# A change to a kernel

A Trainium2 kernel in raw Bass. Each change is traced through the code before it is run; then its result is given, and at the end why.

## The inputs

From the reference program:

~~~python
D_MODEL = 1024
BATCH = 1
SEQ = 256
DEPTH = 2
PLE_DIM = 256
GRID_W = 64
NA_HEADS = 8
NA_HEAD_DIM = 64
NA_ROWS = 8
NA_COLS = 16
NA_BAND = 2 * NA_COLS
NA_NCB = GRID_W // NA_COLS
NA_WIDTH = NA_HEADS * NA_HEAD_DIM
MLA_HEADS = 8
MLA_NOPE = 64
MLA_ROPE = 32
MLA_V = 64
MLA_Q_LORA = 768
MLA_KV_LORA = 256
MLA_WIDTH = MLA_HEADS * MLA_V
ROPE_THETA = 10000.0
Q_BLOCK = 128
N_IN = 3 * NA_WIDTH + MLA_Q_LORA + MLA_KV_LORA + MLA_ROPE + 2 * D_MODEL
D_FF = 2816
N_EXPERTS = 8
TOP_K = 2
D_FF_EXPERT = 3584
N_DENSE = (DEPTH + 1) // 2
N_MOE = DEPTH // 2
DEEPNORM_ALPHA = (2 * DEPTH) ** 0.25
DEEPNORM_BETA = (8 * DEPTH) ** -0.25
LN_EPS = 1e-5
RMS_EPS = 1e-6
MASK_VALUE = -1e30
DEPTH_2 = 1
HEAD_DIM = 64
N_HEADS_A = 4
N_HEADS_C = 4
N_HEADS_D = 4
CONV_CH = 4 * HEAD_DIM
CONV_K = 3
MIX_WIDTH = (N_HEADS_A + N_HEADS_C + N_HEADS_D) * HEAD_DIM + CONV_CH
N_GROUPS = MIX_WIDTH // HEAD_DIM
BLOCK = 128
CMP_LEN = 32
CMP_STRIDE = 16
CMP_HIDDEN = 256
SEL_BLOCK = 64
N_SELECT = 16
def setup_inputs(seed=0):
    out = dict(first_inputs(seed))
    for name, value in second_inputs(seed + 1).items():
        if name != "x":
            out[name + "_2"] = value
    return out
def setup_inputs(seed=0):
    import zlib
    import numpy as np
    out = dict(_drawn_inputs(seed))
    spreads = {}
    factors = {'b_gate': 8.0,
     'q_norm_g': 8.0,
     'w_uq': 2.714,
     'kv_norm_g': 8.0,
     'na_rpb': 8.0,
     'moe_b_router': 3.648,
     'b_gate_2': 8.0,
     'g_q_nsa_2': 8.0,
     'g_k_cmp_2': 8.0,
     'g_k_slc_2': 8.0,
     'g_k_win_2': 8.0,
     'pe_k_cmp_2': 7.783,
     'g_q_dil_2': 8.0,
     'g_k_dil_2': 8.0,
     'g_out_2': 3.729,
     'g_ffn_2': 4.663}
    for name, (base, spread) in spreads.items():
        noise = np.random.default_rng([zlib.crc32(name.encode()), seed]).standard_normal(out[name].shape)
        drawn = base * np.exp(spread * noise) if base else spread * noise
        out[name] = jnp.asarray(drawn.astype(out[name].dtype))
    for name, factor in factors.items():
        out[name] = (out[name] * factor).astype(out[name].dtype)
    return out
~~~

## The kernel

This version passes the check below. Parts that the changes do not touch are left out, as marked.

~~~python
from contextlib import ExitStack
import numpy as np
import concourse.bass as bass
from concourse import mybir
from concourse.alu_op_type import AluOpType as ALU
F32 = mybir.dt.float32
F32R = mybir.dt.float32r
I32 = mybir.dt.int32
U32 = mybir.dt.uint32
ACT = mybir.ActivationFunctionType
AX_X = mybir.AxisListType.X
P = 128
SEQ = 256
QT = SEQ // P
D = 1024
DT = D // P
# ... lines 17 to 61 left out
SLOTS, SLOT = 7, 4096
RING = SLOTS - 2
# ... lines 64 to 93 left out
SHORTS = 6
# ... lines 95 to 112 left out
    out, at = {}, 0
# ... lines 114 to 176 left out
def build(nc, t):
    with ExitStack() as ctx:
        base_of = {}
        def sb(name, shape, dt=F32):
            base_of[name] = -(-nc.sbuf_base // 32) * 32
            return ctx.enter_context(nc.sbuf_tensor(name, shape, dt))
        def parts(name, of, shape, first=0):
            return nc.alloc_sbuf_tensor_at(name, shape, F32R, offset=base_of[of] + 4 * first)
        def sem(name):
            return ctx.enter_context(nc.semaphore(name))
        ring = sb("weight_ring", [P, SLOTS, SLOT])
# ... lines 188 to 211 left out
        def tiles(ap, n):
            return ap.rearrange("p (t s) -> p t s", t=n)
        def const(name):
            return consts[:, slice(*CONST_AT[name])]
        def param(name):
            return params[:, slice(*PARAM_AT[name])]
        ring_lo = [parts(f"weights_rest{i}", "weight_ring", [P, SLOT], SLOT * i) for i in range(SLOTS)]
# ... lines 219 to 225 left out
        merged_parts = [parts("merged_short", "arena_mla", [P, DT, SEQ]), parts("merged_rest", "arena_mla", [P, DT, SEQ], 2048)]
        gates = [work, z]
        q_nope, q_rope, k_nope, k_rope = cut(arena_mla, [NOPE_TILES * SEQ, ROPE_TILES * SEQ, NOPE_TILES * SEQ, SEQ])
        q_nope, q_rope, k_nope = tiles(q_nope, NOPE_TILES), tiles(q_rope, ROPE_TILES), tiles(k_nope, NOPE_TILES)
        o_na, o_mla = [tiles(a, 4) for a in cut(arena_o, [1024, 1024])]
# ... lines 231 to 237 stand in the diff
        ff_silu = arena_mla[:, 2048:3072].rearrange("p (b s) -> p b s", b=2)
        assert base_of["arena_o"] == base_of["work"] + 5 * 4 * DT * SEQ
        ff_x_both = parts("ffn_in_both", "work", [P, 6, DT * SEQ])[:, 0:6:5, :]
        ff_up = std[:, :, :].rearrange("p t s -> p (t s)")
        ff_x = [tiles(ff_x_both[:, i, :], DT) for i in range(2)]
        ff_h = [parts("ffn_hidden_short", "arena_mla", [P, 4, 2, SEQ]), parts("ffn_hidden_rest", "probs", [P, 4, 2, SEQ])]
        assert base_of["probsT"] == base_of["probs"] + 4 * QT * 2 * SEQ
        ff_w = [parts(f"ffn_weights_short{b}", "arena_gate", [P, 2048], 2048 * (1 - b)) for b in range(2)]
        x_tok = arena_bias[:, 0:2048].rearrange("p (t d) -> p t d", t=QT)
        GROUP_W = 4 * CAP
        x_hi = parts("tokens_short", "arena_mla", [P, DT, CAP])
        x_lo = parts("tokens_rest", "arena_mla", [P, DT, CAP], DT * CAP)
        h_hi = parts("hidden_short", "arena_gate", [P, 2, 4, CAP])
        h_lo = parts("hidden_rest", "arena_gate", [P, 2, 4, CAP], 2 * GROUP_W)
# ... lines 252 to 255 left out
        shorts = [parts(f"expert_short{i}", of, [P, 2048], first) for i, (of, first) in enumerate(
# ... lines 257 to 306 left out
        act_ps = [ctx.enter_context(nc.psum_tensor(f"act_ps{i}", [P, 512], F32)) for i in range(2)]
# ... lines 308 to 320 left out
        act_tile_ready, act_tile_done = sem("act_tile_ready"), sem("act_tile_done")
# ... lines 322 to 345 left out
        scores_ready, max_ready, exp_done = sem("scores_ready"), sem("max_ready"), sem("exp_done")
        probs_ready, probsT_ready, probsT_copied = sem("probs_ready"), sem("probsT_ready"), sem("probsT_copied")
        pv_ready, out_copied = sem("pv_ready"), sem("out_copied")
        routed, exp_gap, sel_ready, overflow_ready = sem("routed"), sem("exp_gap"), sem("sel_ready"), sem("overflow_ready")
        moe_here = [sem(f"moe_here{i}") for i in range(SLOTS)]
# ... lines 351 to 357 stand in the diff
        heads_short, heads_split = sem("heads_short"), sem("heads_split")
        heads_w_short, heads_w_split = sem("heads_w_short"), sem("heads_w_split")
        last_y, last_scattered, turn_added = [sem(f"last_y{i}") for i in range(2)], sem("last_scattered"), sem("turn_added")
        y_weighed, place_moved = sem("y_weighed"), sem("place_moved")
        moe_x_short, moe_x_ready = sem("moe_x_short"), sem("moe_x_ready")
# ... lines 363 to 473 left out
        for at, (dmas, what) in enumerate(plan):
# ... lines 475 to 566 left out
        layer_pairs, hybrid_pairs = layer_jobs // 2, hybrid_jobs // 2
        block = ctx.enter_context(nc.Block())
        @block.sync
        def _(sp):
# ... lines 571 to 579 left out
            def load_experts(turn):
# ... lines 581 to 587 left out
                def rest(e):
# ... lines 589 to 628 left out
        def _(pool):
            def load_bias(l):
                pool.dma_start(arena_bias[:, :], t["na_rpb"][l]).then_inc(bias_loaded, 16)
            def mask_bias(l):
                pool.wait_ge(bias_loaded, 16 * (l + 1))
                mask = const("na_mask").unsqueeze(1).to_broadcast([P, BIAS_ROWS, GRID_W])
                for h in range(NA_H):
                    nc.gpsimd.tensor_tensor(na_bias[:, h], na_bias[:, h], mask, ALU.add).then_inc(bias_masked, 1)
# ... lines 637 to 676 left out
            pool.wait_ge(act_tile_done, x_tok_at)
# ... lines 678 to 683 left out
            pool.dma_start(first_rows[0:CAP, :], rows_in[0:CAP, :]).then_inc(first_rows_here, 16)
# ... lines 685 to 698 left out
            pool.wait_ge(act_tile_done, tiles_before[first_in2][0] + 2)
# ... lines 700 to 706 left out
            pool.wait_ge(act_tile_done, conv_inputs - 1)
# ... lines 708 to 717 left out
            pool.wait_ge(act_tile_done, conv_inputs)
            nc.gpsimd.tensor_tensor(grp[:, 2:4, :], conv, cvb, ALU.mult).then_inc(conv_done, 1)
        @block.tensor
        def _(pe):
# ... lines 722 to 728 left out
            def act_bank():
                i = n.a
                n.a += 1
                if i >= 2:
                    pe.wait_ge(act_tile_done, i - 1)
                return act_ps[i % 2]
# ... lines 735 to 748 left out
            def feature_tiles(what, w, rhs, tile=P, after=None):
                for j in range(w.shape[2] // tile):
                    out = act_bank() if what == "A" else dve_bank()
                    m = product(out[0:tile, 0:SEQ], cols(w, j * tile, (j + 1) * tile), rhs, after=after if j == 0 else None)
                    m.then_inc(act_tile_ready if what == "A" else dve_tile_ready, 1)
# ... lines 754 to 757 left out
            def norm_sum(matrix, src, after=None):
                product(act_bank()[:, 0:SEQ], [matrix] * len(src), src, after=after).then_inc(act_tile_ready, 1)
# ... lines 760 to 770 left out
            def attention(first, pairs, fill, turns=None):
                def scores(p):
# ... lines 773 to 785 left out
                    for i in range(QT):
                        tok = slice(i * P, (i + 1) * P)
                        for j, bank in zip(two, score_ps):
                            if j["rope"]:
                                q, k = j["rope"]
                                m = nc.tensor.matmul(bank[:, i * SEQ:(i + 1) * SEQ], q[:, tok], k, start=False, stop=True,
                                                     skip_group_check=True)
# ... lines 793 to 812 left out
                def values(p):
# ... lines 814 to 818 left out
                    for i in range(tiles_k):
                        skip = i * P if two[0]["causal"] else 0
                        for b, j in enumerate(two):
                            m = nc.tensor.matmul(out_ps[j["at"], p % 2 * SEQ + skip:(p % 2 + 1) * SEQ], j["v"][i], probsT[0:ks, b, i, 0:SEQ - skip],
                                                 start=i == 0, stop=two[0]["causal"] or i == tiles_k - 1, skip_group_check=skip > 0)
                    m.then_inc(pv_ready, 1)
                for p in range(pairs + 2 if turns else 0):
# ... lines 826 to 832 left out
                    if p <= pairs:
                        fill(p)
                for p in range(0 if turns else pairs + 1):
# ... lines 836 to 841 left out
                    fill(p)
                    if p:
                        values(first + p - 1)
            def split_product(out, w, at, x_parts, first_k=0):
                short, rest = w
                steps = short.shape[1]
                for k in range(steps):
                    for i, (a, x_part) in enumerate(((short, 0), (short, 1), (rest, 0))):
# ... lines 850 to 855 stand in the diff
                    turned_residual(b, alpha_ident)
            def turned_residual(b, ident):
                for j in range(4):
                    nc.tensor.matmul(acc_ps[b][:, j * P:(j + 1) * P], x[:, b % 2 * 4 + j, b // 2 * P:(b // 2 + 1) * P],
                                     ident, start=j == 0, stop=False, skip_group_check=True)
            def merged_rows(l, after):
                for u in range(4):
                    block, c, _ = layer_units(l)[u]
                    pe.wait_ge(*layer_unit_split(l, u))
                    short, rest = tiles(ff_w[u % 2][:, :], 4), tiles(ring_lo[block % RING][:, c * 2048:(c + 1) * 2048], 4)
                    for i in range(QT):
                        for k in range(4):
                            if u < 2 and i == 0:
                                pe.wait_ge(*after(4 * c + k))
                            for p, (a, w) in enumerate(((0, short), (1, short), (0, rest))):
                                m = nc.tensor.matmul(acc_ps[2 * i + u // 2][:, :], merged_parts[a][:, 4 * c + k, i * P:(i + 1) * P], w[:, k, :],
                                                     start=False, stop=(c == 1 and k == 3 and p == 2), skip_group_check=True)
# ... lines 873 to 876 left out
            def ple_rows(l, after, beside=None):
                for i in range(4, 8):
                    block, c, _ = layer_units(l)[i]
                    pe.wait_ge(*layer_unit_split(l, i))
                    short, rest = tiles(ff_w[i % 2][:, :], 4), tiles(ring_lo[block % RING][:, c * 2048:(c + 1) * 2048], 4)
                    if c == 0:
                        banks = [act_bank(), act_bank()]
                    for r, bank in enumerate(banks):
# ... lines 885 to 890 left out
                        if c:
                            m.then_inc(act_tile_ready, 1)
# ... lines 893 to 897 left out
            def turn_x(l):
                for i in range(QT):
                    for half in range(2):
# ... lines 901 to 903 left out
                        m.then_inc(act_tile_ready, 1)
            def half_terms(bank, w, at, k):
                short, rest = w
# ... lines 907 to 909 left out
                m = nc.tensor.matmul(tiles(bank[:, :], 2), short[:, k, at], both, start=k == 0, stop=True,
                                     skip_group_check=k > 0)
# ... lines 912 to 914 left out
            def first_gate_tiles(w, after):
# ... lines 916 to 918 left out
                for k in range(DT):
                    pe.wait_ge(*after(k))
                    for j, bank in enumerate(banks):
                        m = half_terms(bank, w, slice(j * P, (j + 1) * P), k)
                        if k == DT - 1:
                            m.then_inc(act_tile_ready, 1)
            def swiglu(f_tiles, after):
                units = ffn_units(f_tiles, n)
                for u, (kind, block, c, pair, _) in enumerate(units):
                    pe.wait_ge(ffn_w_split, n.unit + u + 1)
                    half = slice(c * 2048, (c + 1) * 2048)
                    short, rest = ff_w[u % 2][:, :], ring_lo[block % RING][:, half]
                    if kind == "w2":
                        pe.wait_ge(ffn_h_ready, n.pair + pair + 1)
                        short, rest = tiles(short, 2), tiles(rest, 2)
                        for b in range(4):
                            r, half = slice(b // 2 * P, (b // 2 + 1) * P), slice(b % 2 * 512, (b % 2 + 1) * 512)
                            for k in range(2):
                                for i, (w, h) in enumerate(((short, 0), (short, 1), (rest, 0))):
                                    m = nc.tensor.matmul(acc_ps[b][:, :], ff_h[h][:, pair % 4, k, r], w[:, k, half],
                                                         start=(pair == k == i == 0 and not after), stop=(2 * pair + k == f_tiles - 1 and i == 2),
                                                         skip_group_check=True)
# ... lines 941 to 944 left out
                    else:
                        short, rest = tiles(short, DT), tiles(rest, DT)
# ... lines 947 to 950 left out
                        for j in range(2):
# ... lines 952 to 955 left out
                            m.then_inc(act_tile_ready if kind == "w1" else dve_tile_ready, 1)
# ... lines 957 to 959 left out
            def experts(turn):
# ... lines 961 to 966 left out
                def up(it, kind, g, c):
# ... lines 968 to 975 left out
                    short, rest = tiles(shorts[u % SHORTS][:, :], 4), tiles(ring_lo[slot][:, half], 4)
# ... lines 977 to 987 left out
                def down(it, g, c):
# ... lines 989 to 995 left out
                    short, rest = tiles(shorts[u % SHORTS][:, :], 2), tiles(ring_lo[slot][:, half], 2)
# ... lines 997 to 1029 left out
                else:
                    pe.wait_ge(first_rows_here, 16)
                    tokens(0, first_rows)
                    pe.wait_ge(act_tile_done, n.a)
# ... lines 1034 to 1050 left out
                for columns in range(2):
                    done = 0
                    for c in range(2):
# ... lines 1054 to 1057 left out
                        short, rest = tiles(shorts[u % SHORTS][:, :], 2), tiles(ring_lo[slot][:, half], 2)
# ... lines 1059 to 1077 left out
            for l in range(LAYERS):
# ... lines 1079 to 1090 left out
                for i in range(-LAT_UNITS if l else 0, 0):
                    w = in_weights(i)
                    for j in range(2):
                        split_product(dve_bank()[:, 0:SEQ], w, slice(j * P, (j + 1) * P), in_x).then_inc(dve_tile_ready, 1)
                if l:
                    n.block += 2
                for i in range(4):
                    w = in_weights(i)
                    for j in range(2):
                        bank = act_bank() if i < 2 else dve_bank()
                        split_product(bank[:, 0:SEQ], w, slice(j * P, (j + 1) * P), in_x)\
                            .then_inc(act_tile_ready if i < 2 else dve_tile_ready, 1)
# ... lines 1103 to 1111 left out
                for c in range(2):
                    short, rest = in_weights(4 + c)
                    for i in range(QT):
# ... lines 1115 to 1118 left out
                        if c:
                            m.then_inc(act_tile_ready, 1)
# ... lines 1121 to 1125 left out
                for i in (6, 7, 8):
                    w = in_weights(i)
                    for j in range(2):
                        split_product(act_bank()[:, 0:SEQ], w, slice(j * P, (j + 1) * P), lat_x).then_inc(act_tile_ready, 1)
                w = in_weights(9)
                n.block += 3
                for j in range(NOPE_TILES):
                    split_product(dve_bank()[:, 0:SEQ], w, slice(j * P, (j + 1) * P), lat_x, first_k=QLT).then_inc(dve_tile_ready, 1)
                pe.wait_ge(act_tile_done, queries_turned)
                nc.tensor.matmul(dve_bank()[:, :], const("turn"), q_rope, start=True, stop=True).then_inc(dve_tile_ready, 1)
                for i in range(QT):
                    bank = act_bank()
                    for k in range(KVLT):
                        for p, (a, part) in enumerate(((w[0], 0), (w[0], 1), (w[1], 0))):
                            m = nc.tensor.matmul(bank[:, :], lat_x[part][:, QLT + k, i * P:(i + 1) * P], a[:, k, D // 2:D],
                                                 start=(k == p == 0), stop=(k == KVLT - 1 and p == 2))
                    m.then_inc(act_tile_ready, 1)
# ... lines 1143 to 1145 left out
                def heads_tiles(o, j0, j1):
                    for j in range(j0, j1):
                        product(dve_bank()[:, 0:SEQ], cols(heads_w[-1], j * P, (j + 1) * P), k_tiles(o, 4)).then_inc(dve_tile_ready, 1)
                def beside_pair(p):
# ... lines 1150 to 1156 stand in the diff
                        pe.wait_ge(out_copied, layer_pairs * l + NA_H // 2)
                        heads_tiles(o_na, 0, 1)
                        pe.wait_ge(probsT_copied, layer_jobs * (l + 1))
                        heads_tiles(o_na, 1, 2)
                assert layer_turn_ps[l][1] is dve_ps[(n.d + 1) % 2]
                attention(layer_pairs * l, layer_pairs, beside_pair, layer_turn_ps[l])
# ... lines 1163 to 1166 left out
                for j in range(DT):
                    bank, at = dve_bank(), slice(j * P, (j + 1) * P)
                    for k in range(4):
                        if j == 0 and k % 2 == 0:
                            pe.wait_ge(heads_w_split, 2 * l + k // 2 + 1)
                        short = tiles(in_w[k // 2][:, :], 2)[:, k % 2, at]
                        for i, (w, o) in enumerate(((short, 0), (short, 1), (heads_rest[:, k, at], 0))):
# ... lines 1174 to 1180 left out
                def embedding(j0, j1):
                    for j in range(j0, j1):
                        half = slice(j // 2 * 512, (j // 2 + 1) * 512)
                        product(act_bank()[:, :], token_tiles(p_l, j % 2, 2), [w_ple[:, k, half] for k in range(2)])\
                            .then_inc(act_tile_ready, 1)
# ... lines 1186 to 1189 left out
                if l == 0:
# ... lines 1191 to 1193 left out
                    pe.wait_ge(act_tile_done, n.a)
# ... lines 1195 to 1206 left out
                        nc.tensor.matmul(bank[:, 0:8], const("before"), sel[:, 0, 0:EXPERTS], start=True, stop=True)
# ... lines 1208 to 1223 left out
            def two_tiles(bank, lhs, ready, after=None):
                for j in range(2):
                    m = product(bank[:, j * SEQ:(j + 1) * SEQ], [a[:, j * P:(j + 1) * P] for a in lhs], zs, after=None if j else after)
                m.then_inc(ready, 1)
            def token_major(rhs, width):
# ... lines 1229 to 1231 left out
                m.then_inc(act_tile_ready, 1)
            def head_mean_of(squares, count, ready=None):
                bank = act_bank()
                if ready:
                    pe.wait_ge(*ready)
                nc.tensor.matmul(bank[:, 0:count], const("head_mean"), squares, start=True, stop=True)\
                    .then_inc(act_tile_ready, 1)
# ... lines 1239 to 1247 left out
            def split_tiles(u):
# ... lines 1249 to 1251 left out
                m.then_inc(act_tile_ready, 1)
            def split_rows(u):
# ... lines 1254 to 1259 left out
                m.then_inc(act_tile_ready, 1)
# ... lines 1261 to 1263 left out
            product(act_bank()[:, 0:SEQ], two_columns("kca"), zs).then_inc(act_tile_ready, 1)
# ... lines 1265 to 1269 left out
            def stick_scores():
                pe.wait_ge(act_tile_done, conv_inputs - 3)
# ... lines 1272 to 1302 left out
            def compress():
# ... lines 1304 to 1306 left out
                for k in range(16):
                    if k == STICK_FILL:
                        yield
                    for at, bank, win, w in zip(hid_at, banks, (win_k, win_v), (w_k, w_v)):
                        m = nc.tensor.matmul(bank[at, 0:CMP_HID], win[:, k, :], w[:, k, :], start=k == 0, stop=k == 15)
                        if k == 15:
                            m.then_inc(act_tile_ready, 1)
            def turn_hidden():
                pe.wait_ge(act_tile_done, n.a)
                for at in hid_at:
# ... lines 1317 to 1320 left out
                    m.then_inc(act_tile_ready, 1)
            def compressed():
                w2_k, w2_v = [tiles(a, 2) for a in cut(arena_bias[:, CONST2_N:CONST2_N + 6 * HD], [4 * HD, 2 * HD])]
                pe.wait_ge(act_tile_done, n.a)
                bank = act_bank()
                product(bank[:, 0:N_CMP], k_tiles(w2_k, 2), [hid[:, i, :] for i in range(2)])
                product(bank[0:N_CMP, HD:2 * HD], [hid[:, 2 + i, :] for i in range(2)], k_tiles(w2_v, 2)).then_inc(act_tile_ready, 1)
            mix_w = []
            def mix(group, js):
# ... lines 1330 to 1333 left out
                for j in js:
                    for i in range(2):
# ... lines 1336 to 1338 left out
                        m = nc.tensor.matmul(mix_ps[j // 2][:, j % 2 * SEQ:(j % 2 + 1) * SEQ], mix_w[j // 4][:, k, j % 4 * P:(j % 4 + 1) * P],
                                             work[:, k, :], start=first and i == 0 and j % 2 == 0, stop=last and i == 1,
                                             skip_group_check=True)
                    if last and j % 2:
                        m.then_inc(mix_ready, 1)
            def split_mix(group, js, u):
# ... lines 1345 to 1348 left out
                short, rest = tiles(mix_w_parts[u], 4), tiles(ring_lo[block % RING][:, c * 2048:(c + 1) * 2048], 4)
                for j in js:
                    for i in range(2):
                        for p, (w, part) in enumerate(((short, 0), (short, 1), (rest, 0))):
                            m = nc.tensor.matmul(mix_ps[j // 2][:, j % 2 * SEQ:(j % 2 + 1) * SEQ],
                                                 w[:, 2 * group + i - 4 * c, j % 4 * P:(j % 4 + 1) * P], mix_x[group][part][:, i, :],
                                                 start=first and i == p == 0 and j % 2 == 0, stop=last and i == 1 and p == 2,
                                                 skip_group_check=True)
# ... lines 1357 to 1408 left out
        def _(act):
            n = Counts()
            def ready():
                i = n.a
                n.a += 1
                act.wait_ge(act_tile_ready, i + 1)
                return act_ps[i % 2]
            def read(out, func, rows=slice(0, P), width=SEQ, **kw):
                bank = ready()
                nc.scalar.activation(out, bank[rows, 0:width], func, **kw).then_inc(act_tile_done, 1)
# ... lines 1419 to 1422 left out
            def inverse_root_of_sum(two, scale, eps, done):
                read(two[:, 0, :], ACT.Ln, bias=const(eps), scale=scale)
                act.wait_ge(act_tile_done, n.a)
# ... lines 1426 to 1433 left out
            def normed_x(l, which, j, banks):
# ... lines 1435 to 1437 left out
                nc.scalar.activation(x[:, j, :], banks[j // 2][:, j % 2 * SEQ:(j % 2 + 1) * SEQ], ACT.Identity,
                                     bias=param(f"ln{which}_b")[:, at], scale=param(f"ln{which}_g")[:, at]).then_inc(x_ready, 1)
            def inverse_root(out, **kw):
                read(out, ACT.Ln, bias=const("rms_eps")[kw.get("rows", slice(0, P)), :], **kw)
            def attention(first, pairs, fill, between=None, turns=None):
                def exp(a):
                    j = jobs[a]
                    act.wait_ge(max_ready, a + 1)
                    if j["kind"] == "mla" and a >= 2:
                        act.wait_ge(probsT_ready, a - 1)
                    for i in range(QT):
                        ks = width_of(j, i)
                        src = (score_ps[a % 2][:, i * SEQ:(i + 1) * SEQ] if j["kind"] == "mla"
                               else probs[:, a % 2, i, 0:ks])
                        m = nc.scalar.activation(probs[:, a % 2, i, 0:ks], src, ACT.Exp, bias=neg_max[:, a % 2, i:i + 1],
                                                 scale=j["slope"] or 1.0, accum_out=sums[:, a % 2, i:i + 1])
                    m.then_inc(exp_done, 1)
                def copy(a):
                    j = jobs[a]
                    act.wait_ge(probsT_ready, a + 1)
                    if a >= 2:
                        act.wait_ge(pv_ready, a // 2)
                    ks, width = min(P, j["keys"]), sum(SEEN) if j["causal"] else len(j["v"]) * SEQ
                    nc.scalar.activation(probsT[0:ks, a % 2, :, :].rearrange("p t s -> p (t s)")[:, 0:width],
                                         (turns[a % 2] if turns else turn_ps)[0:ks, 0:width], ACT.Copy).then_inc(probsT_copied, 1)
                for p in range(pairs + 1):
                    at = 2 * (first + p)
                    if p:
                        copy(at - 2)
                        if between:
                            between(p, 0)
                        copy(at - 1)
                        if between:
                            between(p, 1)
                    if p < pairs:
                        exp(at)
                        exp(at + 1)
                        fill(p)
            def swiglu(units, clear=False):
                for kind, _, _, pair, _ in units:
# ... lines 1478 to 1480 left out
                    act.wait_ge(act_tile_done, n.a)
# ... lines 1482 to 1501 left out
            def experts(turn):
                base = EXPERTS * turn
                def silu(it, g):
                    act.wait_ge(moe_unit_done, it * UNITS + (moe_unit_of("w1", g, 1) + 1))
                    nc.scalar.activation(moe_h[0:CAP, :], act_ps[0][0:CAP, 0:GROUP_W], ACT.Silu).then_inc(moe_silu_done, 1)
# ... lines 1507 to 1510 left out
                def one(it, e, last):
                    nc.scalar.activation(silu_table[:, 0:1], const("one"), ACT.Silu)
                    for u in range(UNITS):
# ... lines 1514 to 1536 left out
                        ahead = u + SHORTS
# ... lines 1538 to 1565 left out
            for l in range(LAYERS):
# ... lines 1567 to 1571 left out
                for j in range(4):
                    read(q_na[:, j, :], ACT.Copy, scale=HD ** -0.5)
# ... lines 1574 to 1585 left out
                for i in range(QT):
                    read(v_na[:, i, :], ACT.Copy, width=512)
                in_short(7)
                for i in range(ROPE_TILES):
                    read(q_rope[:, i, :], ACT.Copy, scale=MLA_QK ** -0.5)
                in_short(8)
                for j in range(NOPE_TILES):
                    read(q_nope[:, j, :], ACT.Copy, scale=MLA_QK ** -0.5)
                    if j % 2:
                        in_short(9 + j // 2)
                for i in range(QT):
                    read(v_mla[:, i, :], ACT.Copy, width=512)
# ... lines 1598 to 1604 stand in the diff
                            if s % 2 == 0:
                                act.wait_ge(*weights_landed(block))
                            nc.scalar.activation(tiles(in_w[p % 2][:, :], DT)[:, :, at], tiles(ring[:, block % RING, half], DT)[:, :, at],
                                                 ACT.Copy).then_inc(gate_w_short, 1)
                attention(layer_pairs * l, layer_pairs, gate_tiles, turns=layer_turn_ps[l])
                act.wait_ge(act_tile_done, n.a)
                for g in gates:
# ... lines 1612 to 1625 left out
                act.wait_ge(pv_ready, layer_pairs * (l + 1))
# ... lines 1627 to 1629 left out
                def embedding(*js):
                    for j in js:
                        read(embedded[j % 2][:, j // 2 * 512:(j // 2 + 1) * 512], ACT.Copy, width=512)
# ... lines 1633 to 1653 left out
                else:
# ... lines 1655 to 1659 left out
                    act.wait_ge(act_tile_done, n.a)
# ... lines 1661 to 1695 left out
            def rooted(a, done):
                act.wait_ge(act_tile_done, n.a)
# ... lines 1698 to 1723 left out
            def stick_logs(pair):
# ... lines 1725 to 1732 left out
                nc.scalar.activation(to, to, ACT.Ln, bias=const("one")).then_inc(stick_log, 1)
# ... lines 1734 to 1746 left out
            def side(p):
# ... lines 1748 to 1751 left out
                elif p == 1:
                    act.wait_ge(act_tile_done, n.a)
# ... lines 1754 to 1764 left out
                elif p == 3:
# ... lines 1766 to 1768 left out
                    nc.scalar.activation(gu[:, :, 2:2 + SEQ], tiles(bank[:, :], 2), ACT.Copy).then_inc(act_tile_done, 1)
# ... lines 1770 to 1776 left out
                elif p == 5:
# ... lines 1778 to 1782 left out
                    nc.scalar.activation(v_cmp[0:N_CMP, :], bank[0:N_CMP, HD:2 * HD], ACT.Copy).then_inc(act_tile_done, 1)
                    act.wait_ge(act_tile_done, n.a)
# ... lines 1785 to 1795 left out
                elif p == 7:
                    act.wait_ge(out_copied, LAYERS * layer_pairs + 6)
# ... lines 1798 to 1805 left out
            act.wait_ge(out_copied, LAYERS * layer_pairs + hybrid_pairs)
# ... lines 1807 to 1828 left out
        def _(dve):
            n = Counts()
            V = nc.vector
            def ready():
                i = n.d
                n.d += 1
                dve.wait_ge(dve_tile_ready, i + 1)
                return dve_ps[i % 2]
# ... lines 1837 to 1840 left out
            def copy(out, rows=slice(0, P), width=SEQ):
                V.tensor_copy(out, ready()[rows, 0:width]).then_inc(dve_tile_done, 1)
# ... lines 1843 to 1854 left out
            def second_norm(l, summed, order=range(4)):
                for i, b in enumerate(order):
                    dve.wait_ge(*summed(i))
                    V.tensor_tensor(row_part(b), row_part(b), acc_ps[b][:, :], ALU.add).then_inc(z_ready, 1)
# ... lines 1859 to 1898 left out
            def attention(first, pairs, between=None, fill=None, ahead=None, lag=1):
# ... lines 1900 to 1910 left out
                        step(V.tensor_tensor(probs[:, b, :, 0:ks], src[:, :, 0:ks], j["bias"], ALU.add))
# ... lines 1912 to 1914 left out
                            m = V.tensor_tensor_reduce(probs[:, b, i, 0:SEEN[i]], src[:, i, 0:SEEN[i]], j["bias"][:, i, 0:SEEN[i]],
                                                       1.0, MASKED, ALU.add, ALU.max, rinv[:, b, i:i + 1])
# ... lines 1917 to 1941 left out
                        step(V.tensor_tensor(rinv[:, b, :], rinv[:, b, :], j["gate"], ALU.mult))
# ... lines 1943 to 1970 left out
            a_tiles = [0]
            def act_ready():
                i = a_tiles[0]
                a_tiles[0] += 1
                dve.wait_ge(act_tile_ready, i + 1)
                return act_ps[i % 2]
            def act_tiles(k):
                a_tiles[0] += k
                dve.wait_ge(act_tile_done, a_tiles[0])
# ... lines 1980 to 1990 left out
            def in_rest(l, i):
                block, c, _ = in_units(l)[i]
                width = QLT * 256 if i in (6, 7, 8) else 2048
                half = slice(c * 2048, c * 2048 + width)
                dve.wait_ge(lat_w_short, (6 + LAT_UNITS) * l + i - 5)
                V.tensor_tensor(ring_lo[block % RING][:, half], ring[:, block % RING, half], in_w[i % 2][:, 0:width], ALU.subtract)\
                    .then_inc(in_w_split, 1)
# ... lines 1998 to 2003 left out
            def gate_rest(l, p):
                block, c, _ = in_units(l)[FIRST_GATE + p]
                dve.wait_ge(gate_w_short, 12 * l + 2 * (p - 1))
                half = slice(c * 2048, (c + 1) * 2048)
                V.tensor_tensor(ring_lo[block % RING][:, half], ring[:, block % RING, half], in_w[p % 2][:, :], ALU.subtract)\
                    .then_inc(in_w_split, 1)
# ... lines 2010 to 2035 left out
            def swiglu(units):
                w_first = [sem_value for kind, _, _, pair, (_, sem_value) in units if kind == "w2" and pair == 0][0]
                for u, (kind, _, _, pair, _) in enumerate(units):
                    h = ff_silu[:, pair % 2, :]
                    if kind == "w1":
                        if n.pair >= 2:
                            dve.wait_ge(ffn_h_ready, n.pair - 1)
                        for j in range(2):
                            bank = act_ready()
                            V.tensor_reduce(h[:, j * SEQ:(j + 1) * SEQ], halves_of(bank), AX_X, ALU.add).then_inc(act_tile_done, 1)
                    elif kind == "w3":
                        if n.pair >= 1:
                            dve.wait_ge(ffn_h_full, n.pair)
                        for j in range(2):
                            bank = ready()
                            V.tensor_reduce(ff_up[:, j * SEQ:(j + 1) * SEQ], halves_of(bank), AX_X, ALU.add).then_inc(dve_tile_done, 1)
# ... lines 2052 to 2056 left out
                    if kind == "w3":
                        if pair >= 4:
                            dve.wait_ge(down_used, w_first + pair - 4)
                        short, rest = [a[:, pair % 4].rearrange("p f s -> p (f s)") for a in ff_h]
                        dve.wait_ge(ffn_h_full, n.pair)
                        V.tensor_copy(short, h).then_inc(ffn_h_short, 1)
                        dve.wait_ge(ffn_h_short, n.pair)
                        V.tensor_tensor(rest, h, short, ALU.subtract).then_inc(ffn_h_ready, 1)
# ... lines 2065 to 2069 left out
            def router():
                bank = ready()
                V.tensor_tensor(logits, tiles(bank[:, 0:16], QT),
                                param("router_b").unsqueeze(1).to_broadcast([P, QT, 8]), ALU.add).then_inc(dve_tile_done, 1)
# ... lines 2074 to 2087 left out
                V.tensor_tensor(sel[:, :, :], onehot[:, 0], onehot[:, 1], ALU.add).then_inc(sel_ready, 1)
# ... lines 2089 to 2113 left out
            def experts(turn):
# ... lines 2115 to 2124 left out
                def last_rows(it, u):
# ... lines 2126 to 2133 left out
                    if u in ROWS_SUMMED:
# ... lines 2135 to 2137 left out
                        V.scalar_tensor_tensor(own, x_rows, g[:, i:i + 1], own, ALU.mult, ALU.add).then_inc(y_weighed, 1)
# ... lines 2139 to 2141 left out
                def one(it, last):
                    for u in range(UNITS):
# ... lines 2144 to 2153 left out
                        ahead = u + SHORTS
# ... lines 2155 to 2165 left out
            for l in range(LAYERS):
                if l:
                    for j in range(DT + 1):
                        if j < DT:
                            dve.wait_ge(x_ready, DT * (2 * l - 1) + j + 1)
                            V.tensor_copy(in_x[0][:, j, :], x[:, j, :]).then_inc(in_x_short, 1)
# ... lines 2172 to 2177 left out
                for j in range(QLT + KVLT):
# ... lines 2179 to 2184 left out
                    elif j == 1:
                        for half in range(2):
                            dve.wait_ge(x_here[half], 16)
                        V.tensor_copy(in_x[0][:, :, :], x[:, :, :]).then_inc(in_x_short, 1)
                    elif j == 3:
                        dve.wait_ge(in_x_short, 1)
                        V.tensor_tensor(in_x[1][:, :, :], x[:, :, :], in_x[0][:, :, :], ALU.subtract).then_inc(in_x_split, 1)
# ... lines 2192 to 2202 left out
                act_tiles(4 + 2)
                dve.wait_ge(lat_root_ready, 2 * l + 2)
                for j in range(QLT + KVLT):
                    if j < QLT:
                        g, r = param("q_norm_g")[:, l * QLT + j:l * QLT + j + 1], std[:, 1, :]
                    else:
                        g, r = param("kv_norm_g")[:, l * KVLT + j - QLT:l * KVLT + j - QLT + 1], tmp[:, 1, :]
# ... lines 2210 to 2212 left out
                in_rest(l, 6)
                dve.wait_ge(lat_short_ready, l + 1)
                V.tensor_tensor(lat_x[1][:, :, :], lat[:, :, :], lat_x[0][:, :, :], ALU.subtract).then_inc(latents_ready, 1)
                for i in (7, 8, 9):
                    in_rest(l, i)
                for j in range(NOPE_TILES):
                    copy(k_nope[:, j, :])
                in_rest(l, 10)
                act_tiles(QT + ROPE_TILES + NOPE_TILES)
                cos, sin = [const(name).unsqueeze(1).to_broadcast([P, ROPE_TILES, SEQ]) for name in ("cos", "sin")]
                V.tensor_tensor(tmp[:, :, :], tiles(ready()[:, :], ROPE_TILES), sin, ALU.mult)
                step(V.tensor_tensor(q_rope, q_rope, cos, ALU.mult))
                V.tensor_tensor(q_rope, q_rope, tmp[:, :, :], ALU.add).then_inc(dve_tile_done, 1)
                dve.wait_ge(dve_tile_done, n.d)
                V.tensor_tensor(tmp[:, 0, :], ready()[:, 0:SEQ], const("sin"), ALU.mult)
# ... lines 2228 to 2235 stand in the diff
                    half = slice(c * 2048, (c + 1) * 2048)
                    dve.wait_ge(heads_w_short, 2 * l + c + 1)
                    V.tensor_tensor(ring_lo[block % RING][:, half], ring[:, block % RING, half], in_w[c][:, :], ALU.subtract)\
                        .then_inc(heads_w_split, 1)
                for j in range(DT):
                    V.tensor_tensor(merged[:, j, :], ready()[:, 0:SEQ], gates[0][:, j, :], ALU.mult).then_inc(dve_tile_done, 1)
                    if j == 1:
                        output(layer_pairs * (l + 1) - 1)
                        dve.wait_ge(out_copied, layer_pairs * (l + 1))
# ... lines 2245 to 2264 left out
                for j in range(DT):
                    step(V.tensor_tensor(tmp[:, j % 2, :], ready()[:, 0:SEQ], gates[1][:, j, :], ALU.mult))
                    V.tensor_tensor(merged[:, j, :], merged[:, j, :], tmp[:, j % 2, :], ALU.add).then_inc(dve_tile_done, 1)
# ... lines 2268 to 2277 left out
                def token_gates():
# ... lines 2279 to 2283 left out
                    gate = by_k(route[:, 4:8])
# ... lines 2285 to 2328 left out
                else:
# ... lines 2330 to 2332 left out
                    with dve.If(more > 0):
                        for turn in range(1, PASSES):
                            dve.wait_ge(y_summed, QT * turn)
                            for i, b in enumerate(PUT_ORDER):
                                dve.wait_ge(last_scattered, 4 * (turn - 1) + i + 1)
                                V.tensor_tensor(z[:, 2 * b:2 * b + 2, :], z[:, 2 * b:2 * b + 2, :], tiles(acc_ps[b][:, :], 2),
                                                ALU.add).then_inc(turn_added, 1)
                            dve.wait_ge(turn_added, 4 * turn)
                            V.tensor_scalar(last_place, last_place, -float(CAP), None, ALU.add).then_inc(place_moved, 1)
# ... lines 2342 to 2350 left out
            for j in range(DT):
# ... lines 2352 to 2354 left out
                V.tensor_scalar(x[:, j, :], (dve_ps + job_ps[0:2])[j // 2][:, j % 2 * SEQ:(j % 2 + 1) * SEQ], param("ln2_g")[:, at],
                                param("ln2_b")[:, at], ALU.mult, ALU.add).then_inc(x_ready, 1)
# ... lines 2357 to 2362 left out
            V.tensor_copy(in_x[0][:, :, :], z[:, :, :]).then_inc(in2_x_short, 1)
            dve.wait_ge(in2_x_short, 1)
            V.tensor_tensor(in_x[1][:, :, :], z[:, :, :], in_x[0][:, :, :], ALU.subtract).then_inc(in2_x_split, 1)
# ... lines 2366 to 2389 left out
            by_gain(kk[:, 0, :], bank[:, 0:SEQ], param("g_k_direct"), sq_kk).then_inc(dve_tile_done, 1)
# ... lines 2391 to 2403 left out
            def stick_soft_of(pair):
                dve.wait_ge(stick_log, pair + 1)
                at, to = [a[:, 2 * pair:2 * pair + 2, :] for a in (stick_z, stick_work)]
                V.scalar_tensor_tensor(to, at, 0.0, to, ALU.max, ALU.add).then_inc(stick_soft, 1)
# ... lines 2408 to 2423 left out
            def split_group(i, group):
                short, rest = mix_x[group]
                normed = work[:, 2 * group:2 * group + 2, :]
                dve.wait_ge(group_normed, 2 * (i + 1))
                V.tensor_copy(short[:, :, :], normed).then_inc(mix_x_short, 1)
                dve.wait_ge(mix_x_short, i + 1)
                V.tensor_tensor(rest[:, :, :], normed, short[:, :, :], ALU.subtract).then_inc(mix_x_split, 1)
# ... lines 2431 to 2444 left out
            def ahead(p):
                if p == 7:
                    norm_group(1, GROUP_STICK)
            def side(p):
# ... lines 2449 to 2455 left out
                elif p == 2:
# ... lines 2457 to 2459 left out
                    by_gain(qkd[:, 2:4, :], qkd[:, 2:4, :], param("g_k_dil"), sq_qkd[:, 2:4, :]).then_inc(heads_normed, 1)
# ... lines 2461 to 2467 left out
                elif p == 5:
                    dve.wait_ge(head_roots_ready, 4)
                    by_gain(k_cmp, k_cmp, param("g_k_cmp"), sq_cmp).then_inc(heads_normed, 1)
# ... lines 2471 to 2514 left out
def lay_out(inputs):
# ... lines 2516 to 2523 left out
    parts = {
# ... lines 2525 to 2571 left out
~~~

## The check

Each version is built for the chip and then run in the instruction-level simulator with its race detector on. The run must end, and the outputs must be finite and agree with the reference within bounds. A version can fail by a data race, a semaphore race, a deadlock, NaN or inf, wrong values, a read of memory that it has not written, or a refusal by the build. The simulator fills memory that was never written with NaN and refuses most reads of bytes that still belong to an earlier tile.

## Change 1, to the kernel above

~~~diff
--- before.py
+++ after.py
@@ -231,7 +231,8 @@
         na_bias = arena_bias[:, :].rearrange("p (h j c) -> p h j c", h=NA_H, j=BIAS_ROWS)
         lat, merged = work, work
         k_unturned = z[:, 0, :]
-        in_x = [parts(name, "weight_ring", [P, DT, SEQ], SLOT * RING + 2048 * i) for i, name in enumerate(("layer_in_short", "layer_in_rest"))]
+        in_x_both = parts("layer_in_both", "weight_ring", [P, 2, DT * SEQ], SLOT * RING)
+        in_x = [tiles(in_x_both[:, i, :], DT) for i in range(2)]
         lat_x = [parts("latents_short", "arena_o", [P, DT, SEQ]), parts("latents_rest", "probs", [P, DT, SEQ])]
         o_x = [parts("heads_short", "probs", [P, 4, SEQ]), parts("heads_rest", "probs", [P, 4, SEQ], 4 * SEQ)]
         in_w = [parts(f"layer_weights_short{b}", "weight_ring", [P, 2048], SLOT * (RING + 1) + 2048 * b) for b in range(2)]
@@ -351,7 +352,7 @@
         rows_clear, rows_cleared, rows_known, rows_sent = (
             sem("rows_clear"), sem("rows_cleared"), sem("rows_known"), sem("rows_sent"))
         x_rows_here, x_rows_turned = sem("x_rows_here"), sem("x_rows_turned")
-        first_rows_here = sem("first_rows_here")
+        first_rows_here, gate_begun = sem("first_rows_here"), sem("gate_begun")
         y_stored, y_picked, y_summed = sem("y_stored"), sem("y_picked"), sem("y_summed")
         put_picked, put_turned, put_ready = sem("put_picked"), sem("put_turned"), sem("put_ready")
         last_columns = sem("last_columns")
@@ -850,6 +851,16 @@
                         m = nc.tensor.matmul(out, a[:, k, at], x_parts[x_part][:, first_k + k, :], start=(k == i == 0),
                                              stop=(k == steps - 1 and i == 2))
                 return m
+            def both_parts(bank, w, at):
+                short, rest = w
+                for k in range(DT):
+                    if k:
+                        nc.tensor.matmul(bank[:, 0:SEQ], rest[:, k, at], in_x[0][:, k, :], start=False, stop=True, skip_group_check=True)
+                    m = nc.tensor.matmul(tiles(bank[:, :], 2), short[:, k, at], in_x_both[:, :, k * SEQ:(k + 1) * SEQ], start=k == 0,
+                                         stop=True, skip_group_check=k > 0)
+                    if k == 0:
+                        nc.tensor.matmul(bank[:, 0:SEQ], rest[:, k, at], in_x[0][:, k, :], start=False, stop=True, skip_group_check=True)
+                return m
             def residual_rows(l):
                 pe.wait_ge(alpha_ready, l + 1)
                 for b in range(4):
@@ -1150,7 +1161,7 @@
                     if p < layer_pairs:
                         w = in_weights(FIRST_GATE + p)
                         for j in range(2):
-                            split_product(act_bank()[:, 0:SEQ], w, slice(j * P, (j + 1) * P), in_x).then_inc(act_tile_ready, 1)
+                            both_parts(act_bank(), w, slice(j * P, (j + 1) * P)).then_inc(act_tile_ready, 1)
                         n.block += p % 2
                     else:
                         heads_w.append(weights(4, D))
@@ -1598,7 +1609,9 @@
                 in_short(11)
                 def gate_tiles(p):
                     for s in (2 * p, 2 * p + 1):
-                        read(gates[s // DT][:, s % DT, :], ACT.Identity, bias=param("b_gate")[:, l * 16 + s:l * 16 + s + 1])
+                        bank = ready()
+                        nc.scalar.activation(gates[s // DT][:, s % DT, :], bank[:, 0:SEQ], ACT.Identity,
+                                             bias=param("b_gate")[:, l * 16 + s:l * 16 + s + 1]).then_inc(gate_begun, 1)
                         if p + 2 < layer_pairs:
                             block, c, _ = in_units(l)[FIRST_GATE + p + 2]
                             half, at = slice(c * 2048, (c + 1) * 2048), slice(s % 2 * P, (s % 2 + 1) * P)
@@ -2228,8 +2241,23 @@
                 step(V.tensor_tensor(tmp[:, 1, :], k_unturned, const("cos"), ALU.mult))
                 V.tensor_tensor(k_rope, tmp[:, 1, :], tmp[:, 0, :], ALU.add).then_inc(dve_tile_done, 1)
                 dve.wait_ge(dve_tile_done, n.d)
-                attention(layer_pairs * l, layer_pairs, fill=lambda p: in_rest(l, 11) if p == 0 else gate_rest(l, p + 1) if p < layer_pairs - 1 else None, lag=2)
-                act_tiles(QT + 2 * DT)
+                first_gate = a_tiles[0] + QT
+                def gate_sum(s):
+                    dve.wait_ge(gate_begun, 2 * DT * l + s + 1)
+                    gate = gates[s // DT][:, s % DT, :]
+                    V.tensor_tensor(gate, gate, act_ps[(first_gate + s) % 2][:, SEQ:2 * SEQ], ALU.add).then_inc(act_tile_done, 1)
+                def beside_pair(p):
+                    if p == 0:
+                        in_rest(l, 11)
+                    elif p < layer_pairs - 1:
+                        gate_rest(l, p + 1)
+                    gate_sum(2 * p)
+                def in_front_of_pair(p):
+                    if p:
+                        gate_sum(2 * p - 1)
+                attention(layer_pairs * l, layer_pairs, fill=beside_pair, ahead=in_front_of_pair, lag=2)
+                gate_sum(2 * layer_pairs - 1)
+                a_tiles[0] += QT + 2 * DT
                 dve.wait_ge(merge_gates_ready, 2 * l + 1)
                 def heads_rest(c):
                     block = ple_block_at[l] - 3
~~~

### Trace

1. The hunks, in order.
- Hunk 1: `in_x` becomes two views of one float32r tensor `in_x_both`, shape [P, 2, 2048], at element `SLOT * RING` of `weight_ring`.
- Hunk 2: a new semaphore, `gate_begun`.
- Hunk 3: a TensorE helper `both_parts`, which writes all 512 columns of a bank.
- Hunk 4: the gate tiles use `both_parts(act_bank(), ...)`, still incrementing `act_tile_ready`.
- Hunk 5: ScalarE's gate read increments `gate_begun` and no longer `act_tile_done`.
- Hunk 6: VectorE's `gate_sum` adds columns 256..511 of `act_ps` into `gates` and increments `act_tile_done`. `act_tiles(QT + 2 * DT)` goes, and its wait goes with it.

2. Do the bytes and writers of `in_x` move? The offset is 4096 * 5 = 20480 elements. Part 0 covers 20480..22527 and part 1 covers 22528..24575, as before. `in_w` starts at `SLOT * (RING + 1)` = 24576, so there is no overlap. The printed writers, `V.tensor_copy(in_x[0]...)` and `V.tensor_tensor(in_x[1]...)`, go through the list, which now names `layer_in_both`. Earlier products such as `split_product(bank[:, 0:SEQ], w, ..., in_x)` read both parts before attention, and the operand is on TensorE's SBUF side with dim 0 as the partition. This closes.

3. Are the matmuls legal, and is the sum right? The moving operand `in_x_both[:, :, k*256:(k+1)*256]` is [128, 2, 256], which is 512 columns, and the output is one 2 KiB bank. At k = 0 `short` runs with `start=True` over all 512 columns, and `rest` then adds onto columns 0..255, whose bits are set. For k = 1..7 `rest` adds, then `short` adds. The Trainium skill (TensorE: Matmul & The Clock Gate) states that matmuls end in program order, so the increment on the last `short` matmul covers the tile. Columns 0..255 hold short·x0 + rest·x0 and columns 256..511 hold short·x1, the same three terms as `split_product`. ScalarE adds the bias once. The values match.

4. Which bank does `gate_sum` read? `act_tiles(QT + ROPE_TILES + NOPE_TILES)` counts `v_na`, `q_rope` and `q_nope`. ScalarE then reads QT tiles of `v_mla`, then the gates. So the first gate tile has index F = `a_tiles[0] + QT`, and tile s sits in `act_ps[(F + s) % 2]`, the same bank that `ready()` returns on ScalarE. The old total `QT + 2 * DT` = 18 gives 16 gate tiles, so `layer_pairs` = 8. The `gate_begun` target 16·l + s + 1 matches one increment per tile. ScalarE's read completes before that increment, so the two engines do not touch the bank together.

5. Is bank reuse safe? `act_bank` for tile i waits `act_tile_done >= i - 1`. For tile F+s+2 that value is F+s+1, reached by `gate_sum(s)`, which follows ScalarE's read through `gate_begun`. The bank is free by then.

6. Can the new waits form a cycle? VectorE issues `gate_sum` for s = 0 (fill 0), 1 (ahead 1), 2 (fill 1), and so on up to 14 (fill 7), then 15 after attention. The body of VectorE's `attention`, where `ahead` and `fill` are called and for which p, is left out. A `fill` call at p = 8 would wait for s = 16, but the printed lines do not show one. TensorE's `fill(p)` writes tile 2p, which needs `gate_sum(2p-2)`, and tile 2p+1, which needs `gate_sum(2p-1)`. `gate_sum(2p-1)` needs only ScalarE's `fill(p-1)`, which needs TensorE's `fill(p-1)` and comes before `copy(2p-2)`. `gate_sum(2p)` needs ScalarE's `fill(p)`, after `exp(2p+1)`, and only the first tile of TensorE's `fill(p)`. ScalarE's `short` copy into `in_w[p % 2]` follows the read of tile 2p+1. No cycle appears among the printed lines.

7. `act_tile_done` now has two incrementing engines at the border between `v_mla` and the gates. Are their increments ordered? ScalarE's `v_mla` reads bring the count to F-1 and F. `gate_sum(0)` brings F+1 and waits `gate_begun >= 16·l + 1`. That increment sits on a later ScalarE activation. The Trainium skill (PSUM — Partial Sum Buffer) calls the ScalarE queue strict FIFO and says that attached increments fire on completion. TensorE's wait for tile F+1 is `>= F`, issued before or beside `gate_sum(0)`. It can be met only by the second `v_mla` read, provided that increments on the ScalarE queue land in order, and the gate read also stands behind `exp(0)` and `exp(1)`. This closes, though narrowly.

8. Is the border after the gates ordered? ScalarE runs `act.wait_ge(act_tile_done, n.a)` straight after attention, with n.a = F+16. Only `gate_sum(15)` reaches it, and ScalarE makes no increment in between. That line orders all 16 sums before the `for g in gates` work and before the later `embedding` reads that increment the semaphore again. `gate_sum(15)` waits `gate_begun >= 16·l + 16`, given in ScalarE's `fill(7)`, before that wait. There is no cycle here.

9. What did the removed `act_tiles` wait cover? It was `act_tile_done >= F+16`, ordering VectorE after ScalarE's gate writes. Now each gate write is covered by `gate_begun`, and `dve.wait_ge(merge_gates_ready, 2 * l + 1)` follows. The merge line reads `gates[0]` after that wait, which by its name follows ScalarE's gate pass; its increment is left out. With `act.wait_ge(act_tile_done, n.a)` ahead of that pass, VectorE's own writes to `gates` are ordered before its later read. `a_tiles[0]` advances by 18 as before.

10. Does `gate_sum` clash with neighbours? It has one SBUF input, `gate`, and one PSUM input, both from partition 0, which is legal. It writes `work` (s = 0..7) and `z` (s = 8..15), slices that ScalarE already wrote at the same point. `k_unturned` = `z[:, 0, :]` is read by a stepped VectorE instruction before attention, long before s = 8. Successive sums touch different slices. Columns 256..511 of `act_ps` are newly written. `layer_turn_ps[l][1]` is asserted to be a `dve_ps` bank; the definition of `layer_turn_ps[l][0]` is left out. A bank that alternates gate tiles through the whole attention is already claimed whole by `act_bank`.

11. Weighing. No printed line gives a certain fault. Possible ones, in order of meeting: a semaphore race on `act_tile_done` at the `v_mla` border (step 7), then a deadlock from the unprinted placement of `ahead` and `fill` (step 6). The riskiest new access is VectorE's read of `act_ps[(first_gate + s) % 2][:, SEQ:2 * SEQ]`. It is closed in front by `dve.wait_ge(gate_begun, 2 * DT * l + s + 1)` and behind by `pe.wait_ge(act_tile_done, i - 1)`. The forecast is a pass.

Verdict before the run: it passes the check (chance of passing: 66 in 100).

### Result

The version passed the check.

## Why change 1 passed

A near version read memory that it had not written, or went out of bounds:

~~~text
RuntimeError: Attempt to read data for sbuf tensor layer_in_both_60 (id: 35) accessed memory that's potentially conflicting with
  - layer_in_short_58 (line 184, 
~~~

From that version to this one:

~~~diff
--- before.py
+++ after.py
@@ -232,6 +232,6 @@
         lat, merged = work, work
         k_unturned = z[:, 0, :]
-        in_x = [parts(name, "weight_ring", [P, DT, SEQ], SLOT * RING + 2048 * i) for i, name in enumerate(("layer_in_short", "layer_in_rest"))]
         in_x_both = parts("layer_in_both", "weight_ring", [P, 2, DT * SEQ], SLOT * RING)
+        in_x = [tiles(in_x_both[:, i, :], DT) for i in range(2)]
         lat_x = [parts("latents_short", "arena_o", [P, DT, SEQ]), parts("latents_rest", "probs", [P, DT, SEQ])]
         o_x = [parts("heads_short", "probs", [P, 4, SEQ]), parts("heads_rest", "probs", [P, 4, SEQ], 4 * SEQ)]
~~~

The tightest place is the new operand `in_x_both[:, :, k * SEQ:(k + 1) * SEQ]` in `both_parts`. The deciding rule comes from the message and the check: the simulator refuses most reads, under one tensor name, of bytes last written under another name.

In the near version `in_x` still named `layer_in_short` and `layer_in_rest`, at elements 20480..22527 and 22528..24575 of `weight_ring`. The writers, `V.tensor_copy(in_x[0]...)` and `V.tensor_tensor(in_x[1]...)`, wrote under those names. `layer_in_both` covers the same 20480..24575, and no printed line wrote it. The message names that pair: a read of `layer_in_both_60` conflicting with `layer_in_short_58`. The reader is likely the `short` matmul at `k == 0`, the first printed use of `in_x_both`.

The line `in_x = [tiles(in_x_both[:, i, :], DT) for i in range(2)]` makes both parts views of one tensor, so writers and readers share the name.

The second tight place, VectorE's read of `act_ps[(first_gate + s) % 2][:, SEQ:2 * SEQ]`, is held by `dve.wait_ge(gate_begun, 2 * DT * l + s + 1)` in front and `pe.wait_ge(act_tile_done, i - 1)` behind; a version without them is not run. The simulator pass settles nothing about the chip.

The trace in hindsight. Step 2 decided it: the writers go through `in_x`, which now names `layer_in_both`. Step 11 ranked the PSUM read as riskiest; the near run failed on the naming instead.

One sentence of step 6 is false: ScalarE's copy into `in_w[p % 2]` does not as a whole follow the read of tile 2p+1. The copy stands inside `for s in (2 * p, 2 * p + 1)`, so there are two copies, each over `slice(s % 2 * P, (s % 2 + 1) * P)`, the first after the read of tile 2p and the second after the read of tile 2p+1. Each overwrites only the weight columns of the tile just read.

Steps 6, 8, 9 and 10 rested on left-out lines: VectorE's `attention`, the gate pass, the increment of `merge_gates_ready`, `layer_turn_ps`. Step 7 assumed in-order increments on ScalarE. The pass settles, for the simulator only, both doubts of step 11: no semaphore race on `act_tile_done` was reported at the `v_mla` border, and the placement of `ahead` and `fill` gave no deadlock.

To carry over. When a change adds a tensor over bytes that other tensors already name, so that one matmul can read two parts at once, check that the bytes it reads were last written under the new name. Making the old names views of the new tensor does that here.
